# A change to a kernel

A Trainium2 kernel in raw Bass. Each change is traced through the code before it is run; then its result is given, and at the end why.

## The inputs

From the reference program:

~~~python
D_MODEL = 1024
BATCH = 1
SEQ = 512
DEPTH = 2
N_MIXERS = 2
EPS = 1e-6
SSM_EXPAND = 2
SSM_D_INNER = SSM_EXPAND * D_MODEL
SSM_HEAD_DIM = 64
SSM_HEADS = SSM_D_INNER // SSM_HEAD_DIM
SSM_GROUPS = 8
SSM_HEADS_PER_GROUP = SSM_HEADS // SSM_GROUPS
SSM_STATE = 128
SSM_CONV = 4
SSM_CHUNK = 128
SSM_BC_DIM = SSM_GROUPS * SSM_STATE
SSM_CONV_DIM = SSM_D_INNER + 2 * SSM_BC_DIM
SSM_IN_DIM = SSM_D_INNER + SSM_CONV_DIM + SSM_HEADS
ATT_HEAD_DIM = 64
ATT_Q_HEADS = D_MODEL // ATT_HEAD_DIM
ATT_KV_HEADS = 4
ATT_GQA = ATT_Q_HEADS // ATT_KV_HEADS
ATT_WIDTH = ATT_Q_HEADS * ATT_HEAD_DIM
ATT_KV_WIDTH = ATT_KV_HEADS * ATT_HEAD_DIM
ATT_IN_DIM = 2 * ATT_WIDTH + 2 * ATT_KV_WIDTH
WINDOW = 128
ATT_BLOCK = 128
ROPE_THETA = 500000.0
ROPE_DIM = ATT_HEAD_DIM // 4
N_SSM_LAYERS = (DEPTH + 1) // 2
N_ATT_LAYERS = DEPTH // 2
CHUNK = 64
D_CONV = D_MODEL // 2
N_CONV_GROUPS = 4
CONV_WIDTH = 31
D_POOL = D_MODEL // 2
POOL_WINDOWS = (2, 4, 8, 16)
HG_HEADS = 8
HG_DV = HG_DK
def setup_inputs(seed=0):
    out = dict(first_inputs(seed))
    for name, value in second_inputs(seed + 1).items():
        if name != "x":
            out[name + "_2"] = value
    return out
def setup_inputs(seed=0):
    import zlib
    import numpy as np
    out = dict(_drawn_inputs(seed))
    spreads = {}
    factors = {'att_sinks': 6.453,
     'cp_dw_b_2': 8.0,
     'cp_ln_g_2': 3.464,
     'cp_ln_b_2': 8.0,
     'cp_pool_scale_2': 2.769,
     'hg_gn_g_2': 3.843}
    for name, (base, spread) in spreads.items():
        noise = np.random.default_rng([zlib.crc32(name.encode()), seed]).standard_normal(out[name].shape)
        drawn = base * np.exp(spread * noise) if base else spread * noise
        out[name] = __import__('jax').numpy.asarray(drawn.astype(out[name].dtype))
    for name, factor in factors.items():
        out[name] = (out[name] * factor).astype(out[name].dtype)
    return out
~~~

## The kernel

This version passes the check below. Parts that the changes do not touch are left out, as marked.

~~~python
from contextlib import ExitStack
import concourse.bass as bass
import numpy as np
from concourse import mybir
ALU = mybir.AluOpType
ACT = mybir.ActivationFunctionType
AX = mybir.AxisListType
F32 = mybir.dt.float32
F32R = mybir.dt.float32r
I32 = mybir.dt.int32
U32 = mybir.dt.uint32
P = 128
L = 512
D = 1024
KT = D // P
NCH = L // P
EPS = 1e-6
SI = 2048
SH = 32
SG = 8
HPG = SH // SG
HD = 64
SB0, SC0, SDT0 = 2 * SI, 2 * SI + 1024, 2 * SI + 2048
TAPS = 4
KVH = 4
CW = 31
SHIFTS = 4
CB = P // SHIFTS
GW = L + CW + 1 - SHIFTS
POOLW = (2, 4, 8, 16)
HH = 8
LEVELS = (64, 32, 16, 8, 4, 2, 1)
HP = P // 2
DFF = 2816
FT = DFF // P
UC = 256
LEAD = {"ssm": 2, "att": 2, "cp": 2, "up0": 1, "hg": 1, "up1": 1}
HALVES = 4
# ... lines 39 to 45 stand in the diff
C_ID, C_CAUSAL, C_BAND, C_RESET, C_RC, C_INV, C_SIGN = 0, 128, 256, 512, 1024, 1088, 1089
C_N = 1090
PARTNER = [d + 8 if d < 8 else d - 8 if d < 16 else d for d in range(32)]
P_CONVW, P_DW = 0, 128
P_PRE, P_POST, P_CONVB, P_GATE, P_MIX, P_FFN, P_FINAL, P_GN = 256, 272, 288, 320, 336, 352, 368, 376
P_DWB, P_LNG, P_LNB, P_PSC, P_LB, P_SKIP = 384, 388, 392, 396, 400, 416
def shape_constants():
    i = np.arange(P)
    c = np.zeros((P, C_N), np.float32)
    c[:, C_ID:C_ID + P] = np.eye(P)
    c[:, C_CAUSAL:C_CAUSAL + P] = i[:, None] <= i[None, :]
    c[:, C_BAND:C_BAND + P] = np.where(i[None, :] > i[:, None], 0.0, NEG)
    c[:, C_BAND + P:C_BAND + 2 * P] = np.where(i[None, :] <= i[:, None], 0.0, NEG)
    c[:, C_SIGN] = [-1.0 if d % 64 < 8 else 1.0 for d in i]
    c[:, C_RESET:C_RESET + L] = np.arange(L)[None, :] % P != 0
    for g, w in enumerate(POOLW):
        c[:, C_RC + 16 * g:C_RC + 16 * g + 16] = 1.0 / np.minimum(np.arange(16) + 1, w)
    inv = np.float32(500000.0) ** (-np.arange(0, 16, 2, dtype=np.float32) / np.float32(16))
# ... lines 64 to 72 left out
PI_BELOW = 3.1415925
# ... lines 74 to 79 left out
class Unit:
    def __init__(self, w, pieces, k0, kt, tiles, first, last):
        self.w, self.pieces, self.k0, self.kt = w, pieces, k0, kt
        self.tiles, self.first, self.last = tiles, first, last
        self.cols = max(c + n for c, _, n in pieces)
# ... lines 85 to 96 left out
    whole = [(0, KT)]
# ... lines 98 to 134 left out
def build(nc, x, positions, pre_norm, post_norm, ssm_w_in, ssm_conv_w, ssm_conv_b, ssm_dt_bias,
          ssm_a_log, ssm_d, ssm_gate_norm, ssm_w_out, att_w_in, att_sinks, att_w_out, norm_mix,
# ... lines 137 to 177 left out
    with ExitStack() as ctx:
        def sb(name, shape, dt=F32):
            return ctx.enter_context(nc.sbuf_tensor(name, shape, dt))
        def sem(name):
            return ctx.enter_context(nc.semaphore(name))
        cst = sb("cst", [P, C_N])
# ... lines 184 to 196 left out
        rstd = sb("rstd", [P, L])
# ... lines 198 to 201 left out
        class Region:
            def __init__(self, at=0):
                self.at = at
            def take(self, name, shape, dt=F32):
                size = 4
                for d in shape[1:]:
                    size *= d
                t = nc.alloc_sbuf_tensor_at(name, shape, dt, offset=a0 + self.at)
                self.at += -(-size // 32) * 32
                assert self.at <= arena_bytes, (name, self.at)
                return t
        ident = cst[:, C_ID:C_ID + P]
        R = Region()
        xin = R.take("xin", [P, NCH, D])
        prow = R.take("prow", [P, 4, P])
        skip_raw = R.take("skip_raw", [16, 2])
        R = Region()
        y = R.take("m_y", [P, 16, L])
        after_y = R.at
        raw = R.take("m_raw", [P, 2, TAPS - 1 + L])
        xs = R.take("m_xs", [P, 2, 4, L])
        sz = R.take("m_sz", [P, 2, L])
        xdt = R.take("m_xdt", [P, NCH, HPG * HD])
        xde = R.take("m_xde", [P, NCH - 1, HPG * HD])
        Bt = R.take("m_Bt", [P, NCH - 1, P])
        cbm = R.take("m_cbm", [P, NCH, P])
        G = R.take("m_G", [P, HPG, L])
        EC = R.take("m_EC", [P, HPG, L])
        Hs = R.take("m_Hs", [P, NCH - 1, HPG * HD])
        cd = R.take("m_cd", [P, HPG, NCH])
        tokT = R.take("m_tokT", [P, 3, NCH, SH])
# ... lines 233 to 241 stand in the diff
        geps = R.take("m_geps", [P, L])
        R = Region()
        oh = R.take("a_oh", [P, KT, L], F32R)
        ol = R.take("a_ol", [P, KT, L], F32R)
        yo_a = nc.alloc_sbuf_tensor_at("a_yo", [P, KT, L], F32, offset=a0 + R.at)
        qraw = R.take("a_qraw", [P, 2, L])
        kvraw = R.take("a_kvraw", [P, L])
        qr = R.take("a_qr", [P, 2, 2, L])
        kd = R.take("a_kd", [P, 2, L])
        vt = R.take("a_vt", [P, 2, NCH, HD])
        rtmp = R.take("a_rtmp", [P, 2, L])
        sgate = R.take("a_sgate", [P, 2, 2, L])
        T = Region(R.at)
        pp = R.take("a_pp", [P, 2, 2, 2, UC])
        pT = R.take("a_pT", [P, 2, 2, 2, P])
        srow = R.take("a_srow", [P, 2, 24])
        sinks = R.take("a_sinks", [P, 16])
# ... lines 259 to 262 left out
        R = Region()
# ... lines 264 to 278 left out
        R = Region()
# ... lines 280 to 282 left out
        R = Region()
# ... lines 284 to 299 left out
        gp = [ctx.enter_context(nc.psum_tensor(f"gp{i}", [P, L], F32)) for i in range(4)]
        banks = ctx.enter_context(nc.psum_tensor("mp", [P, 4, L], F32))
        mp01 = banks[:, 0:2, :]
        mp = [banks[:, i, :] for i in range(4)]
# ... lines 304 to 309 left out
        bank_read = [sem(f"bank_read{i}") for i in range(4)]
# ... lines 311 to 316 left out
        norm_landed, par_landed, prm_turned, x_turned = (sem(s) for s in (
            "norm_landed", "par_landed", "prm_turned", "x_turned"))
# ... lines 319 to 322 left out
        dt_a, dt_v, dt_turned, tok_ready = (sem(s) for s in ("dt_act", "dt_vec", "dt_turned", "tok_ready"))
# ... lines 324 to 359 left out
        def tile_taken(eng, t):
            eng.wait_ge(bank_read[t % 4], t // 4 + 1)
# ... lines 362 to 382 left out
        def load_norms(eng):
            def rows(r0, n, src):
                eng.dma_start(prow[r0:r0 + n, 2, :], src).then_inc(norm_landed, 16)
# ... lines 386 to 391 left out
            rows(112, 8, final_g.rearrange("(t p) -> t p", p=P))
            rows(120, 8, hg_gn_g.rearrange("l (t p) -> (l t) p", p=P))
        def load_parameters(eng):
            def load(dst, src):
                eng.dma_start(dst, src).then_inc(par_landed, 16)
            def rows(s, r0, n, src):
                load(prow[r0:r0 + n, s, :], src)
            load(cst[:, C_ID + P:], shape_const[:, C_ID + P:])
            rows(0, 0, P, ssm_conv_w.rearrange("o k (t p) -> (o k t) p", p=P))
            for m in range(8):
                taps_of = cp_dw_w[0, m * SHIFTS:min((m + 1) * SHIFTS, CW), :].rearrange("k (r c) -> r k c", c=CB)
                n = CB * min(SHIFTS, CW - m * SHIFTS)
                load(prow[m * 16:(m + 1) * 16, 1, 0:n].rearrange("r (k c) -> r k c", c=CB), taps_of)
            load(prow[112:P, 1, P - CB:], cp_dw_w[0, CW - 1, :].rearrange("(r c) -> r c", c=CB))
            rows(3, 0, 4, cp_dw_b.rearrange("l (t p) -> (l t) p", p=P))
            rows(3, 4, 4, cp_ln_g.rearrange("l (t p) -> (l t) p", p=P))
            rows(3, 8, 4, cp_ln_b.rearrange("l (t p) -> (l t) p", p=P))
# ... lines 409 to 416 stand in the diff
                cols = slice(i * 2 * P, (i + 1) * 2 * P)
                sp.dma_start(xin[:, :, cols], x[0, :, cols].rearrange("(c p) d -> p c d", p=P)).then_inc(in_landed[i], 16)
            load_x(0)
            load_x(1)
            for q, (u, i) in enumerate(halves):
                un, s = units[u], q % HALVES
                if q == EARLY:
                    load_x(2)
                    load_x(3)
                if q == HALVES:
                    load_parameters(sp)
                if q >= HALVES:
                    if s < EARLY and q < 2 * HALVES:
                        sp.wait_ge(early_split, s + 1)
                    else:
                        sp.wait_ge(lo_landed[s], 16 * (q // HALVES - (s < EARLY)))
                ka, kb = rows_of(u, i)
                dst = stage[:, s, 0:(kb - ka) * un.cols].rearrange("p (k n) -> p k n", k=kb - ka)
                for c, n0, w in un.pieces:
                    src = un.w[(un.k0 + ka) * P:(un.k0 + kb) * P, n0:n0 + w].rearrange("(k p) n -> p k n", p=P)
                    sp.dma_start(dst[:, :, c:c + w], src).then_inc(landed[s], 16)
# ... lines 438 to 451 left out
        def _(pool):
            count = [0] * HALVES
            for q, (u, i) in enumerate(halves):
                un, s = units[u], q % HALVES
                ka, kb = rows_of(u, i)
                part = slice(0, (kb - ka) * un.cols)
# ... lines 458 to 465 left out
                pool.tensor_scalar(wh[:, s, part], stage[:, s, part], 1.0, 1.0, ALU.mult, ALU.mult).then_inc(hi_done, 1)
                if q < EARLY:
                    pool.wait_ge(hi_done, q + 1)
                    pool.tensor_tensor(wl[:, s, part], stage[:, s, part], wh[:, s, part].bitcast(F32),
                                       ALU.subtract).then_inc(early_split, 1)
                    continue
                pool.tensor_scalar(wl[:, s, part], stage[:, s, part], -1.0, 1.0, ALU.mult,
                                   ALU.mult).then_inc(neg_done, 1)
                pool.wait_ge(neg_done, q + 1 - EARLY)
                pool.dma_start(wl[:, s, part], stage[:, s, part], accum_op=ALU.add).then_inc(lo_landed[s], 16)
        @block.tensor
        def _(pe):
# ... lines 478 to 484 left out
            def weights_at(u, k):
                un, half = units[u], int(k >= units[u].kt // 2)
                ka, kb = rows_of(u, half)
                s, at = place[u, half] % HALVES, (k - ka) * un.cols
                return wh[:, s, at:at + un.cols], wl[:, s, at:at + un.cols]
            def granules(name, hi, lo, split, lead=0, after_first=None, ahead=None, sum_early=False, leave=0, parts=2):
                u0, u1, t0, _ = phases[name]
                u1 -= leave
                for k in range(KT if lead else 0):
# ... lines 494 to 498 left out
                    for u in range(u0, u0 + lead):
# ... lines 500 to 502 left out
                        for m, t in enumerate(units[u].tiles):
                            if k == 0 and t >= 4:
                                pe.wait_ge(bank_read[t % 4], t // 4)
                            cols = slice(m * P, (m + 1) * P)
                            bank = gp[t % 4]
                            pe.matmul(bank[:, :], wvh[:, cols], hi(k), start=(k == 0), stop=False)
                            pe.matmul(bank[:, :], wvl[:, cols], hi(k), start=False, stop=False)
                            mm = pe.matmul(bank[:, :], wvh[:, cols], lo(k), start=False, stop=(k == KT - 1))
# ... lines 511 to 518 left out
                for u in range(u0 + lead, u1):
                    un = units[u]
                    if len(un.tiles) > 2:
                        for half in range(2):
                            weights_whole(u, half)
                            ka, kb = rows_of(u, half)
                            for m, t in enumerate(un.tiles):
                                if half == 0 and un.first and t >= 4:
                                    pe.wait_ge(bank_read[t % 4], t // 4)
                                cols = slice(m * P, (m + 1) * P)
                                for k in range(ka, kb):
# ... lines 530 to 533 left out
                                    bank = gp[t % 4]
                                    pe.matmul(bank[:, :], wvh[:, cols], hi(kk), start=un.first and k == 0, stop=False)
                                    pe.matmul(bank[:, :], wvl[:, cols], hi(kk), start=False, stop=False)
                                    mm = pe.matmul(bank[:, :], wvh[:, cols], lo(kk), start=False,
# ... lines 538 to 544 left out
                    for m, t in enumerate(un.tiles):
                        bank = gp[t % 4]
                        if m == 0:
                            weights_whole(u, 0)
                        if un.first and t >= 4:
                            pe.wait_ge(bank_read[t % 4], t // 4)
                        for k in range(un.kt):
# ... lines 552 to 558 left out
                            cols = slice(m * P, (m + 1) * P)
# ... lines 560 to 562 left out
                            pe.matmul(bank[:, :], wvh[:, cols], hi(kk), start=start, stop=False)
                            pe.matmul(bank[:, :], wvl[:, cols], hi(kk), start=False, stop=False)
                            mm = pe.matmul(bank[:, :], wvh[:, cols], lo(kk), start=False, stop=stop)
# ... lines 566 to 586 left out
            def post_sum(i):
# ... lines 588 to 597 left out
                for c in range(NCH):
                    mm = pe.matmul(mp[2][:, c * P:(c + 1) * P], rstd[:, c:c + 1].to_broadcast([P, P]), ident,
                                   start=True, stop=True)
                mm.then_inc(post_spread, 1)
            def turn_x(k):
# ... lines 603 to 608 left out
                for c in range(NCH):
                    mm = pe.transpose(mp[1 + k % 2][:, c * P:(c + 1) * P], xin[:, c, k * P:(k + 1) * P], ident)
                mm.then_inc(x_turned, 1)
            def turn_rows(slots):
                for s in slots:
                    rows = 48 if s == 3 else P
                    mm = pe.transpose(mp[0][:, s * P:s * P + rows], prow[0:rows, s, :], ident[0:rows, 0:rows])
                mm.then_inc(prm_turned, 1)
            pe.wait_ge(const_landed, 16)
            for k in range(2):
                turn_x(k)
            pe.wait_ge(norm_landed, 16 * N_NORM)
            turn_rows((2,))
            turn_x(2)
            def mamba():
                gran = h_granules("ssm", "pre0", LEAD["ssm"], lambda: sum_squares(pre_round[0]),
                                  lambda k: turn_x(k + 3))
                run(gran, 6)
                pe.wait_ge(par_landed, 16 * N_PAR)
                pe.wait_ge(skip_ready, 1)
                pe.wait_ge(prm_ready, 1)
                turn_rows((0, 1, 3))
# ... lines 631 to 639 stand in the diff
                    for t in range(2):
                        pe.wait_ge(silu_done, 4 * g + t + 1)
                        if g:
                            pe.wait_ge(y_read, 2 * g)
                        for c in range(NCH):
                            mm = pe.transpose(mp[t][:, c * P:(c + 1) * P], xg[:, t, c * P:(c + 1) * P], ident)
                        mm.then_inc(xt_ready, 1)
                    pe.wait_ge(silu_done, 4 * g + 4)
                    if g:
                        pe.wait_ge(h_ready, g)
                    pe.wait_ge(tok_ready, 1)
                    for c in range(NCH - 1):
                        mm = pe.transpose(mp[2][:, c * P:(c + 1) * P], xg[:, 2, c * P:(c + 1) * P], ident)
                    mm.then_inc(bt_ready, 1)
                    for c in range(NCH):
                        s = slice(c * P, (c + 1) * P)
                        mm = pe.matmul(mp[3][:, s], xg[:, 2, s], xg[:, 3, s], start=True, stop=True)
                    mm.then_inc(cb_ready, 1)
                def spread(g, h):
# ... lines 659 to 666 left out
                    rows = slice(h % 2 * 2 * SH, (h % 2 + 1) * 2 * SH)
                    pe.matmul(mp[h % 2][:, :], pick[rows, hd:hd + 1].to_broadcast([2 * SH, P]), acs_hl[rows, :],
# ... lines 669 to 677 left out
                def y_tile(g, t):
# ... lines 679 to 682 left out
                    for c in range(NCH):
                        s = slice(c * P, (c + 1) * P)
# ... lines 685 to 726 left out
            def attention():
                gran = h_granules("att", "pre1", LEAD["att"], lambda: sum_squares(pre_round[1]), sum_early=True, parts=4)
                def turn_v(h):
# ... lines 730 to 732 left out
                    for c in range(NCH):
                        mm = pe.transpose(mp[2][:, c * P:(c + 1) * P], kvraw[:, c * P:(c + 1) * P], ident)
                    mm.then_inc(v_turned, 1)
                def scores(h, q):
# ... lines 737 to 741 left out
                    for b in range(2):
                        t, n = q // 2, 2 * (q % 2) + b
                        for j in range(2):
                            k0 = max(n - 1, 0) * P
                            w = (n + 1) * P - k0
                            rows = slice(j * HD, (j + 1) * HD)
# ... lines 748 to 751 left out
                def turn_p(h, i):
# ... lines 753 to 755 left out
                    for j in range(2):
                        for half in range(2):
                            if i % 4 or half:
                                mm = pe.transpose(mp[2][:, (2 * j + half) * P:(2 * j + half + 1) * P],
                                                  pp[:, i // 2 % 2, j, i % 2, half * P:(half + 1) * P], ident)
# ... lines 761 to 841 left out
            def last_tile():
                u0, t = phases["down1"][1] - 2, out_tile("down1", KT - 1)
                for half in range(2):
                    tokens = slice(half * UC, (half + 1) * UC)
                    bank = gp[(t + half) % 4]
                    pe.wait_ge(bank_read[(t + half) % 4], (t + half) // 4)
# ... lines 848 to 867 left out
            def hgrn():
                gran = h_granules("hg", "pre4", LEAD["hg"], lambda: sum_squares(pre_round[4]))
                def level(n, s):
# ... lines 871 to 881 left out
                    for c in range(NCH):
# ... lines 883 to 886 left out
                        for half in range(2):
                            rows = slice(half * HP, (half + 1) * HP)
# ... lines 889 to 898 left out
                def turn_k(n):
# ... lines 900 to 903 left out
                    for c in range(NCH - 1):
                        mm = pe.transpose(mp[2][:, c * P:(c + 1) * P], Ke[:, c, :], ident)
                    mm.then_inc(kt_turned, 1)
                def states(n):
# ... lines 908 to 911 left out
                    for c in range(NCH - 1):
                        cs = slice(c * P, (c + 1) * P)
                        mm = pe.matmul(mp[2][:, cs], Kt[:, c, :], hvt[:, b, j, cs], start=True, stop=True)
                    mm.then_inc(hst_ready, 1)
                def turn_v(p, j):
# ... lines 917 to 921 left out
                    for c in range(NCH):
                        mm = pe.transpose(mp[2][:, c * P:(c + 1) * P], hvt[:, p % 2, j, c * P:(c + 1) * P], ident)
                    mm.then_inc(vt_turned, 1)
                def output(n):
# ... lines 926 to 931 left out
                    for c in range(NCH):
                        cs = slice(c * P, (c + 1) * P)
# ... lines 934 to 968 left out
            def turn_out(k):
# ... lines 970 to 972 left out
                for c in range(NCH):
                    mm = pe.transpose(mp[k % 2][:, c * P:(c + 1) * P], val[:, k % 2, c * P:(c + 1) * P], ident)
                mm.then_inc(out_turned, 1)
            def turn_half(half):
                pe.wait_ge(value_ready, value0["out"] + KT + half)
                pe.wait_ge(out_copied, KT - 2 + half)
                for c in range(2):
                    at = (2 * half + c) * P
                    mm = pe.transpose(mp[1 - half][:, c * P:(c + 1) * P], val[:, 1, at:at + P], ident)
# ... lines 982 to 999 left out
        def _(act):
            steps = [0]
            def step(ins):
                ins.then_inc(act_step, 1)
                steps[0] += 1
                return steps[0]
            def after(n=None):
                act.wait_ge(act_step, steps[0] if n is None else n)
# ... lines 1008 to 1010 left out
            def square(r, k, src):
# ... lines 1012 to 1020 left out
                act.activation(dst, src, ACT.Square).then_inc(sq_ready, 1)
# ... lines 1022 to 1027 left out
            def take_rstd(r):
                load_ln()
                act.wait_ge(sum_ready, r + 1)
                inverse_root(mp[3], D, rstd[:, :]).then_inc(rstd_ready, 1)
            def post_norm_of(i, aside=None):
                for k in range(KT):
# ... lines 1034 to 1039 left out
                    square(post_round[i], k, gp[t % 4][:, :])
                act.wait_ge(sum_ready, post_round[i] + 1)
                if post_round[i] == own_eps:
                    ins = act.activation(root[:, 0:NCH], banks[:, :, 0], ACT.Sqrt, scale=1.0 / D)
                else:
                    ins = act.activation(root[:, 0:NCH], banks[:, :, 0], ACT.Sqrt, bias=eps_col[:, 0:1], scale=1.0 / D)
                ins.then_inc(post_root, 1)
# ... lines 1047 to 1062 left out
            act.dma_start(ident, shape_const[:, C_ID:C_ID + P]).then_inc(const_landed, 16)
# ... lines 1064 to 1068 left out
            def mamba():
                u, ab, e, w, lw = dtmp[0:5]
                act.wait_ge(par_landed, 16 * N_PAR)
                act.activation(hcol[:, 2:3], hcol[:, 1:2], ACT.Exp).then_inc(dt_a, 1)
                tile_taken(act, 0)
                act.activation(u[:, :], u[:, :], ACT.Identity, bias=hcol[:, 0:1]).then_inc(dt_read, 1)
# ... lines 1075 to 1077 left out
                act.activation(e[:, :], ab[:, :], ACT.Exp, scale=-1.0).then_inc(dt_a, 1)
                act.wait_ge(dt_v, 1)
                act.activation(lw[:, :], w[:, :], ACT.Ln).then_inc(dt_a, 1)
                act.wait_ge(dt_v, DT_V - 1)
                act.activation(dtmp[7][:, :], dtmp[7][:, :], ACT.Exp).then_inc(dt_a, 1)
# ... lines 1083 to 1108 left out
                def fall_within(g, h):
                    if h == 0 and g == 0:
                        act.wait_ge(tok_ready, 1)
                    for c in range(NCH):
                        s = slice(c * P, (c + 1) * P)
                        f = tokT[:, 0, c, HPG * g + h:HPG * g + h + 1]
                        ins = act.activation(G[:, h, s], mp[h % 2][:, s], ACT.Relu, bias=f, scale=-1.0)
                    ins.then_inc(seg_ready, 1)
# ... lines 1117 to 1167 left out
                act.dma_start(posi[:, :], positions[0:1, :].to_broadcast([P, L])).then_inc(posi_landed, 16)
                act.dma_start(sinks[:, :], att_sinks[0:1, :].to_broadcast([P, 16])).then_inc(posi_landed, 16)
# ... lines 1170 to 1276 left out
                def take(p, j):
                    if j in (2, 3):
                        v, f, done = hb[:, p % 2, j - 2, :], ACT.Sigmoid, fsig_ready
                    elif j >= 6:
                        v, f, done = hg[:, (2 * p + j - 6) % 3, :], ACT.Silu, hgate_ready
                    else:
                        return
                    tile_taken(act, t0 + 8 * p + j)
                    act.activation(v, v, f).then_inc(done, 1)
# ... lines 1286 to 1356 left out
            def last_norm():
# ... lines 1358 to 1366 left out
                for half in range(2):
                    tokens, rows = slice(half * UC, (half + 1) * UC), slice(2 * half, 2 * half + 2)
# ... lines 1369 to 1378 left out
                    act.activation(rows_out[:, c, :], rows_out[:, c, :], ACT.Copy,
                                   scale=rstd[:, c:c + 1]).then_inc(odd_ready, 1)
# ... lines 1381 to 1393 left out
        def _(dve):
            steps = [0]
            def step(ins):
                ins.then_inc(dve_step, 1)
                steps[0] += 1
                return steps[0]
            def after(n=None):
                dve.wait_ge(dve_step, steps[0] if n is None else n)
# ... lines 1402 to 1405 left out
            def low(n, hi, lo):
                dve.wait_ge(hi_ready, n + 1)
                dve.tensor_tensor(lo, val[:, n % 2, :], hi.bitcast(F32), ALU.subtract).then_inc(split_done, 1)
# ... lines 1409 to 1413 left out
            def low_of_x(v, k):
# ... lines 1415 to 1417 left out
                if v <= 2:
                    dve.wait_ge(hi_ready, n + 1)
                    dve.scalar_tensor_tensor(hl[:, k, :], xT[:, k, :], prm[:, col:col + 1], hh[:, k, :].bitcast(F32),
                                             ALU.mult, ALU.subtract).then_inc(split_done, 1)
# ... lines 1422 to 1425 left out
            def post_norm_of(i, yo):
                v = i + 1
                dve.wait_ge(post_root, i + 1)
                dve.reciprocal(rstd[:, 0:NCH], root[:, 0:NCH]).then_inc(rstd_ready, 1)
# ... lines 1430 to 1457 left out
            dve.wait_ge(par_landed, 16 * N_PAR)
            dve.tensor_copy(prow[32:48, 3, :].rearrange("t (j d) -> t j d", j=2),
                            skip_raw[:, :].unsqueeze(2).to_broadcast([16, 2, HD])).then_inc(skip_ready, 1)
            dve.wait_ge(rstd_ready, pre_round[0] + 1)
            def tables():
# ... lines 1463 to 1467 left out
                step(dve.tensor_scalar(posf[:, :], posf[:, :], cst[:, C_INV:C_INV + 1], None, ALU.mult))
                after()
                for dst, shift in ((sinT, 0.0), (cosT, 0.25)):
# ... lines 1471 to 1476 left out
                    src = posf
                    for c in parts:
                        step(dve.scalar_tensor_tensor(t1[:, :], t0[:, :], -c, src[:, :], ALU.mult, ALU.add))
                        after()
                        src = t1
# ... lines 1482 to 1484 left out
                    ins = dve.tensor_scalar(dst[:, :], t1[:, :], PI_BELOW, -PI_BELOW, ALU.min, ALU.max)
                    if shift:
                        ins.then_inc(trig_ready, 1)
                    else:
                        step(ins)
                        after()
                        step(dve.tensor_scalar(dst[:, :], dst[:, :], cst[:, C_SIGN:C_SIGN + 1], None, ALU.mult))
            def mamba():
                u, e, w, lw, a, dt, dx, co = (dtmp[0], dtmp[2], dtmp[3], dtmp[4], dtmp[5], dtmp[6],
                                              dtmp[8], dtmp[9])
                df = dtmp[7]
                step(dve.memset(raw[:, :, 0:TAPS - 1], 0.0))
                step(dve.memset(sqsum[:, :], 0.0))
                def take(g, j):
                    t, n = ssm0 + 6 * g + j, 4 * g + j
                    tile_whole(dve, t)
                    if j >= 4:
                        if g:
                            dve.wait_ge(yg_ready, 2 * g - 5 + j)
                        dst = sz[:, j - 4, :]
                    else:
                        if n >= 2:
                            dve.wait_ge(conv_done, n - 1)
# ... lines 1508 to 1514 stand in the diff
                step(dve.tensor_copy(prm[:, 0:2 * P], mp[0][:, 0:2 * P]))
                dve.tensor_copy(prm[:, 3 * P:432], mp[0][:, 3 * P:432]).then_inc(prm_ready, 1)
                dve.wait_ge(prm_ready, 2)
                dve.wait_ge(dt_a, 2)
                step(dve.tensor_scalar(hcol[:, 3:4], hcol[:, 2:3], -1.0, None, ALU.mult))
                dve.tensor_scalar(w[:, :], e[:, :], 1.0, None, ALU.add).then_inc(dt_v, 1)
                dve.wait_ge(dt_v, 1)
                step(dve.tensor_scalar(co[:, :], w[:, :], -1.0, None, ALU.add))
                step(dve.reciprocal(dx[:, :], w[:, :]))
                after()
                step(dve.tensor_tensor(co[:, :], e[:, :], co[:, :], ALU.subtract))
                after()
                step(dve.tensor_tensor(co[:, :], co[:, :], dx[:, :], ALU.mult))
                dve.wait_ge(dt_a, 3)
                after()
                step(dve.tensor_tensor(co[:, :], co[:, :], lw[:, :], ALU.add))
                after()
                step(dve.scalar_tensor_tensor(dt[:, :], u[:, :], 0.0, co[:, :], ALU.max, ALU.add))
# ... lines 1533 to 1552 stand in the diff
                    v = xs[:, g % 2, j, :]
                    for i in range(TAPS - 2, -1, -1):
                        col = P_CONVW + i * 32 + conv_tile(g, j)
                        ins = dve.scalar_tensor_tensor(v, raw[:, n % 2, i:i + L], prm[:, col:col + 1], v,
                                                       ALU.mult, ALU.add)
                        if i:
                            step(ins)
                            after()
                        else:
                            ins.then_inc(conv_done, 1)
                def scale_x(g, t):
                    dve.wait_ge(xt_ready, 2 * g + t + 1)
                    if t == 0 and g:
                        dve.wait_ge(y_ready, 2 * g)
                    src = mp[t][:, :].rearrange("p (c h d) -> p c h d", c=NCH, h=2)
                    for dst, i, n in ((xdt, 1, NCH), (xde, 2, NCH - 1)):
                        o = dst[:, :, t * P:(t + 1) * P].rearrange("p c (h d) -> p c h d", h=2)
                        f = tokT[:, i, 0:n, HPG * g + 2 * t:HPG * g + 2 * t + 2].unsqueeze(3).to_broadcast([P, n, 2, HD])
                        ins = dve.tensor_tensor(o, src[:, 0:n], f, ALU.mult)
                        if i == 1:
                            step(ins)
                    ins.then_inc(xt_read, 1)
                def mask_cb(g):
                    dve.wait_ge(cb_ready, g + 1)
                    m = cst[:, C_CAUSAL:C_CAUSAL + P].unsqueeze(1).to_broadcast([P, NCH, P])
# ... lines 1578 to 1588 left out
                def recur(g):
                    dve.wait_ge(st_ready, g + 1)
                    step(dve.tensor_copy(Hs[:, 0, :], mp[2][:, 0:256]))
                    for c in (1, 2):
                        after()
                        f = cd[:, :, c].unsqueeze(2).to_broadcast([P, HPG, HD])
# ... lines 1595 to 1597 left out
                        ins = dve.tensor_tensor(Hs[:, c, :], Hs[:, c, :],
                                                mp[2][:, 256:512] if c == 1 else mp[3][:, 0:256], ALU.add)
                        if c == 1:
                            step(ins)
                    ins.then_inc(h_ready, 1)
                def gate_y(g, t):
# ... lines 1604 to 1618 left out
                    ins = dve.tensor_tensor(sqsum[:, :], sqsum[:, :], sq[:, t, :], ALU.add)
                    if n < 15:
                        step(ins)
                        after()
                    else:
                        ins.then_inc(gate_sq, 1)
                def low_y(k):
                    dve.wait_ge(hi_ready, split0["y"] + k + 1)
                    dve.tensor_tensor(yl[:, k, :], y[:, k, :], (hh if k < KT else hl)[:, k % KT, :].bitcast(F32),
                                      ALU.subtract).then_inc(split_done, 1)
                for g in range(SG + 1):
                    p = g - 1
                    for slot in range(6):
# ... lines 1632 to 1644 left out
                                chunk_decay(p, 2)
                                chunk_decay(p, 3)
                                recur(p)
                                products(p, 2)
                                products(p, 3)
                            elif slot == 4:
                                if g == SG - 1:
                                    conv(g, 3)
                                gate_y(p, 0)
                            elif slot == 5:
                                gate_y(p, 1)
                        if g < SG and slot >= 4:
                            take(g, slot)
                        if g < SG and 1 <= slot <= (4 if g < SG - 1 else 3):
                            conv(g, slot - 1)
                        if g == 0 and slot == 5:
                            dve.wait_ge(dt_turned, 1)
# ... lines 1662 to 1667 stand in the diff
                                low_y(k)
                        if g == SG and slot:
                            for k in y_split[slot]:
                                low_y(k)
                for k in range(14, 16):
                    low_y(k)
                dve.wait_ge(gate_sum, 1)
                dve.tensor_scalar(geps[:, :], mp[3][:, :], EPS * (D / P) / SI, EPS * EPS * (D / P), ALU.mult,
                                  ALU.add).then_inc(gate_eps, 1)
                for k in range(KT):
                    t = out_tile("ssm_out", k)
                    dve.wait_ge(sq_ready, KT * post_round[0] + k + 1)
                    dve.tensor_copy(yo_m[:, k, :], gp[t % 4][:, :]).then_inc(bank_read[t % 4], 1)
                    if k == 0:
                        dve.wait_ge(gate_eps, 1)
                        dve.tensor_tensor(sqsum[:, :], sqsum[:, :], geps[:, :], ALU.add).then_inc(sq_added, 1)
                    add_square(dve, post_round[0], k)
# ... lines 1685 to 1687 left out
            def attention():
                def mask_scores(h, q):
# ... lines 1690 to 1693 left out
                    band = cst[:, C_BAND:C_BAND + UC]
                    src = mp01[:, :, :].rearrange("p j (b k) -> p j b k", b=2)
                    v, mx = pp[:, s, :, :, :], srow[:, s, 0:4]
                    if q % 2:
                        v, src = v.rearrange("p j b k -> p (j b) k"), src.rearrange("p j b k -> p (j b) k")
                        dve.tensor_tensor(v, src, band.unsqueeze(1).to_broadcast([P, 4, UC]),
# ... lines 1700 to 1702 left out
                    else:
                        step(dve.tensor_tensor(v[:, :, 0, P:], src[:, :, 0, P:],
                                               band[:, P:].unsqueeze(1).to_broadcast([P, 2, P]), ALU.add))
                        dve.tensor_tensor(v[:, :, 1, :], src[:, :, 1, :], band.unsqueeze(1).to_broadcast([P, 2, UC]),
# ... lines 1707 to 1712 left out
                    sk = sinks[:, HPG * h + 2 * t:HPG * h + 2 * t + 2].unsqueeze(2).to_broadcast([P, 2, 2])
# ... lines 1714 to 1718 left out
                    dve.tensor_tensor(four(8), sk, four(0), ALU.subtract).then_inc(m_ready, 1)
# ... lines 1720 to 1738 left out
                def take(h, j):
                    t = att_tile(h, j)
                    tile_whole(dve, t)
                    if h and j == 2:
                        dve.wait_ge(v_copied, h)
                    dst = qraw[:, j, :] if j < 2 else kvraw[:, :] if j == 2 else sgate[:, h % 2, j - 3, :]
                    dve.tensor_tensor(dst, gp[t % 4][:, :], rstd[:, :], ALU.mult).then_inc(bank_read[t % 4], 1)
                def rope(h, j):
                    rows = slice(0, P if j < 2 else HD)
                    src = qraw[rows, j, :] if j < 2 else kvraw[rows, :]
# ... lines 1749 to 1753 left out
                    shuffled = step(dve.stream_shuffle(rtmp[rows, 0, :], src, PARTNER))
                    step(dve.tensor_tensor(rtmp[rows, 1, :], src, cosT[rows, :], ALU.mult))
# ... lines 1756 to 1758 left out
                    ins = dve.tensor_tensor(dst, rtmp[rows, 0, :], rtmp[rows, 1, :], ALU.add)
                    if j == 1:
                        ins.then_inc(q1_ready, 1)
                    else:
                        step(ins)
# ... lines 1764 to 1815 left out
                for k in range(KT):
                    t = out_tile("att_out", k)
                    dve.wait_ge(sq_ready, KT * post_round[1] + k + 1)
                    dve.tensor_copy(yo_a[:, k, :], gp[t % 4][:, :]).then_inc(bank_read[t % 4], 1)
# ... lines 1820 to 1830 left out
            def add_to_x(name, v):
                for k in range(KT + (v != 6)):
                    if v == 6 and k == KT - 1:
                        add_square(dve, pre_round[v], k - 1)
                    elif k < KT:
                        t = out_tile(name, k)
                        tile_whole(dve, t)
                        dve.tensor_tensor(xT[:, k, :], gp[t % 4][:, :], xT[:, k, :], ALU.add).then_inc(bank_read[t % 4], 1)
# ... lines 1839 to 1847 left out
            def conv_setup():
                step(dve.memset(apad[:, :, 0:CW - 1], 0.0))
                step(dve.memset(apad[:, :, CW - 1 + L:], 0.0))
                step(dve.tensor_tensor(eye[:, :], ident[:, 0:CB], ident[:, CB:2 * CB], ALU.add))
                for b in (2, 3):
                    after()
                    step(dve.tensor_tensor(eye[:, :], eye[:, :], ident[:, b * CB:(b + 1) * CB], ALU.add))
                after()
                step(dve.memset(ub[:, :, 0:16], 0.0))
            def conv_pool():
                t0 = tiles_of("cp")[0]
                def tap_matrix(t):
                    cols = prm[:, P_DW:P_DW + P].rearrange("p (m r) -> p m r", m=8)[:, :, SHIFTS * t:SHIFTS * (t + 1)]
                    step(dve.tensor_tensor(taps[:, :, t, :, :],
                                           eye[:, :].unsqueeze(1).unsqueeze(1).to_broadcast([P, 8, SHIFTS, CB]),
                                           cols.unsqueeze(3).to_broadcast([P, 8, SHIFTS, CB]), ALU.mult))
                    after()
                    dve.memset(taps[P - CB:, 7, t, :, :], 0.0).then_inc(taps_ready, 1)
                def take(i):
                    half, j = i // 4, i % 2
                    if i >= 8:
                        dst = ub[:, i - 8, 16:]
                    elif i % 4 < 2:
                        dst = sig[:, j, :]
                    else:
                        dst = apad[:, 2 * half + j, CW - 1:CW - 1 + L]
                    tile_whole(dve, t0 + i)
                    dve.tensor_tensor(dst, gp[(t0 + i) % 4][:, :], rstd[:, :], ALU.mult).then_inc(bank_read[(t0 + i) % 4], 1)
# ... lines 1876 to 1882 left out
                def window(g):
                    tile_taken(dve, t0 + 8 + g)
                    src, w = ub[:, g, :], 1
                    while w < POOLW[g]:
                        dst = ws[:, 0 if w in (1, 4) else 1, :]
                        step(dve.tensor_tensor(dst[:, 2 * w - 1:], src[:, 2 * w - 1:], src[:, w - 1:16 + L - w], ALU.add))
                        after()
                        src, w = dst, 2 * w
                    d = window_out(g)
                    step(dve.tensor_scalar(d, src[:, 16:], 1.0 / w, None, ALU.mult))
                    after()
                    step(dve.tensor_tensor(d[:, 0:16], src[:, 16:32], cst[:, C_RC + 16 * g:C_RC + 16 * g + 16], ALU.mult))
                    after()
                    dve.tensor_tensor(d, d, ub[:, g, 16:], ALU.subtract).then_inc(window_ready, 1)
# ... lines 1897 to 1908 left out
                for g in range(4):
                    dve.wait_ge(hi_ready, n0 + g + 1)
                    dve.tensor_tensor(cl[:, 4 + g, :], ub[:, g, 16:], ch[:, 4 + g, :].bitcast(F32),
                                      ALU.subtract).then_inc(split_done, 1)
# ... lines 1913 to 1920 left out
                for t in range(4):
                    dve.wait_ge(hi_ready, n0 + 4 + t + 1)
                    dve.tensor_tensor(cl[:, t, :], acc[:, t, :], ch[:, t, :].bitcast(F32),
                                      ALU.subtract).then_inc(split_done, 1)
                add_to_x("cp_out", 3)
            def ffn(i, v):
                t0, n0 = tiles_of(f"up{i}")[0], split0[f"up{i}"]
                for n in range(FT // 2):
                    for j in range(2):
                        t = t0 + 4 * n + j
                        tile_whole(dve, t)
                        dve.tensor_tensor(sq[:, j, :], gp[t % 4][:, :], rstd[:, :], ALU.mult).then_inc(bank_read[t % 4], 1)
                    for j in range(2):
                        t = t0 + 4 * n + 2 + j
                        tile_whole(dve, t)
                        dve.tensor_tensor(value_slot(n0 + 2 * n + j), gp[t % 4][:, :], rstd[:, :],
                                          ALU.mult).then_inc(bank_read[t % 4], 1)
# ... lines 1938 to 1945 left out
            def hgrn():
# ... lines 1947 to 1950 left out
                step(dve.tensor_tensor(lbc[:, 0, :], l1, s0, ALU.subtract))
                dve.tensor_tensor(lbc[:, 1, :], l0, s0, ALU.subtract).then_inc(lb_diff, 1)
# ... lines 1953 to 1963 left out
                def take(p, j):
                    t, b = t0 + 8 * p + j, p % 2
                    tile_whole(dve, t)
                    if j < 6:
                        if p >= 2:
                            dve.wait_ge(ho_ready, 2 * (p - 1))
                        dst = (hq, hb, hvt)[j // 2][:, b, j % 2, :]
                    else:
                        dst = hg[:, (2 * p + j - 6) % 3, :]
                    dve.tensor_tensor(dst, gp[t % 4][:, :], rstd[:, :], ALU.mult).then_inc(bank_read[t % 4], 1)
# ... lines 1974 to 1979 left out
                def scan(p, j):
                    dve.wait_ge(ln_f, 2 * p + j + 1)
                    b = hb[:, p % 2, j, :]
                    dve.tensor_tensor_scan(b, cst[:, C_RESET:C_RESET + L], b, 0.0, ALU.mult, ALU.add).then_inc(hb_ready, 1)
# ... lines 1984 to 1986 left out
                def level_diff(m):
# ... lines 1988 to 1995 left out
                    ref = bl[:, :, w - 1:w].to_broadcast([P, L // (2 * w), w])
                    step(dve.tensor_tensor(xl, bl, ref, ALU.subtract))
                    dve.tensor_tensor(xr, ref, br, ALU.subtract).then_inc(diff_ready, 1)
# ... lines 1999 to 2008 left out
                def collect(m):
                    n, s = m // 8, m % 8
                    dve.wait_ge(lv_ready, m + 1)
                    if s == 0:
# ... lines 2013 to 2016 left out
                        lm = lmask[:, len(LEVELS) * HP:].unsqueeze(1).to_broadcast([P, NCH, P])
                        dst = SM[:, n % 2, :].rearrange("p (c t) -> p c t", c=NCH)
                        src = mp[m % 2][:, :].rearrange("p (c t) -> p c t", c=NCH)
                    else:
# ... lines 2021 to 2023 left out
                        lm = lm.unsqueeze(1).to_broadcast([P, NCH, HP // w, w])
                        dst = SM[:, n % 2, :].rearrange("p (c n k w) -> p c n k w", c=NCH, k=2, w=w)[:, :, :, 1, :]
                        src = mp[m % 2][:, 0:NCH * HP].rearrange("p (c n w) -> p c n w", c=NCH, w=w)
                    dve.copy_predicated(dst, lm.bitcast(U32), src).then_inc(lv_read, 1)
                def key_diff(n):
# ... lines 2029 to 2031 left out
                    dve.tensor_tensor(Ke[:, :, :], b[:, :, P - 1:P].to_broadcast([P, 3, P]), b,
                                      ALU.subtract).then_inc(ke_diff, 1)
# ... lines 2034 to 2105 left out
            for half in range(2):
                t, col = out_tile("down1", KT - 1), P_FINAL + KT - 1
                tokens, rows = slice(half * UC, (half + 1) * UC), slice(2 * half, 2 * half + 2)
                dve.wait_ge(last_half, half + 1)
                dve.tensor_tensor(xT[:, KT - 1, tokens], gp[(t + half) % 4][:, 0:UC], xT[:, KT - 1, tokens],
# ... lines 2111 to 2116 left out
                dve.reciprocal(rstd[:, rows], root[:, rows]).then_inc(rstd_ready, 1)
                dve.wait_ge(rstd_ready, pre_round[6] + 1 + half)
                c = 2 * half
                dve.tensor_scalar(rows_out[:, c, :], rows_out[:, c, :], rstd[:, c:c + 1], None,
                                  ALU.mult).then_inc(even_ready, 1)
INPUTS = ["x", "positions", "pre_norm", "post_norm", "ssm_w_in", "ssm_conv_w", "ssm_conv_b", "ssm_dt_bias",
          "ssm_a_log", "ssm_d", "ssm_gate_norm", "ssm_w_out", "att_w_in", "att_sinks", "att_w_out",
# ... lines 2124 to 2142 left out
~~~

## The check

Each version is built for the chip and then run in the instruction-level simulator with its race detector on. The run must end, and the outputs must be finite and agree with the reference within bounds. A version can fail by a data race, a semaphore race, a deadlock, NaN or inf, wrong values, a read of memory that it has not written, or a refusal by the build. The simulator fills memory that was never written with NaN and refuses most reads of bytes that still belong to an earlier tile.

## Change 1, to the kernel above

~~~diff
--- before.py
+++ after.py
@@ -39,7 +39,7 @@
 HALF = KT * UC // 2
 NEG = -1.0e30
 MAGIC = 1.5 * 2.0 ** 23
-N_PAR = 19
+N_PAR = 25
 N_NORM = 8
 EARLY = 2
 DT_V = 3
@@ -233,9 +233,10 @@
         acs_hl = R.take("m_acs_hl", [P, L], F32R)
         pick = R.take("m_pick", [P, SH], F32R)
         R = Region(after_y - 12 * 2048)
-        dtmp = [R.take(f"m_dt{i}", [SH, L]) for i in range(10)]
-        acs = R.take("m_acs", [SH, L])
-        hcol = R.take("m_hcol", [SH, 4])
+        dtmp = [R.take(f"m_dt{i}", [P, P]) for i in range(10)]
+        acs = R.take("m_acs", [P, P])
+        acs_parts = R.take("m_acs_parts", [P, 2, P], F32R)
+        hcol = Region(after_y - 2048).take("m_hcol", [P, 4])
         yl = nc.alloc_sbuf_tensor_at("m_yl", [P, 16, L], F32R, offset=a0)
         R = Region(after_y)
         yo_m = R.take("m_yo", [P, KT, L])
@@ -409,8 +410,9 @@
             rows(3, 12, 4, cp_pool_scale.rearrange("l (t p) -> (l t) p", p=P))
             rows(3, 16, 16, hg_lb_logits.rearrange("l (t p) -> (l t) p", p=P))
             load(skip_raw[:, :], ssm_d.rearrange("o (t j) -> (o t) j", j=2))
-            load(hcol[:, 0:1], ssm_dt_bias.rearrange("o h -> h o"))
-            load(hcol[:, 1:2], ssm_a_log.rearrange("o h -> h o"))
+            for c in range(NCH):
+                load(hcol[c * SH:(c + 1) * SH, 0:1], ssm_dt_bias.rearrange("o h -> h o"))
+                load(hcol[c * SH:(c + 1) * SH, 1:2], ssm_a_log.rearrange("o h -> h o"))
         @block.sync
         def _(sp):
             def load_x(i):
@@ -631,9 +633,7 @@
                 def turn_dt():
                     pe.wait_ge(dt_v, DT_V)
                     for i, src in enumerate((acs, dtmp[6], dtmp[8])):
-                        for c in range(NCH):
-                            mm = pe.transpose(mp[2][:, (i * NCH + c) * SH:(i * NCH + c + 1) * SH],
-                                              src[:, c * P:(c + 1) * P], ident[0:SH, 0:SH])
+                        mm = pe.transpose(mp[2][:, i * P:(i + 1) * P], src[:, :], ident)
                     mm.then_inc(dt_turned, 1)
                 def turn_and_cb(g):
                     xg = xs[:, g % 2]
@@ -1508,7 +1508,12 @@
                         dst = raw[:, n % 2, TAPS - 1:]
                     dve.tensor_tensor(dst, gp[t % 4][:, :], rstd[:, :], ALU.mult).then_inc(bank_read[t % 4], 1)
                 tile_whole(dve, 0)
-                dve.tensor_tensor(u[:, :], gp[0][0:SH, :], rstd[0:SH, :], ALU.mult).then_inc(bank_read[0], 1)
+                for c in range(NCH):
+                    cols = slice(c * P, (c + 1) * P)
+                    ins = dve.tensor_tensor(u[c * SH:(c + 1) * SH, :], gp[0][0:SH, cols], rstd[0:SH, cols], ALU.mult)
+                    if c < NCH - 1:
+                        step(ins)
+                ins.then_inc(bank_read[0], 1)
                 take(0, 0)
                 take(0, 1)
                 dve.wait_ge(prm_turned, 2)
@@ -1533,20 +1538,21 @@
                 after()
                 step(dve.tensor_scalar(a[:, :], dt[:, :], hcol[:, 3:4], None, ALU.mult))
                 after()
-                step(dve.tensor_tensor_scan(acs[:, :], cst[0:SH, C_RESET:C_RESET + L], a[:, :], 0.0,
-                                            ALU.mult, ALU.add))
+                step(dve.tensor_tensor_scan(acs[:, :], cst[:, C_RESET:C_RESET + P], a[:, :], 0.0, ALU.mult, ALU.add))
                 after()
+                dve.tensor_scalar(df[:, :], acs[:, :], -1.0, acs[:, P - 1:P], ALU.mult, ALU.add).then_inc(dt_v, 1)
+                step(dve.tensor_copy(acs_parts[:, 0, :], acs[:, :]))
+                after()
+                step(dve.tensor_tensor(acs_parts[:, 1, :], acs[:, :], acs_parts[:, 0, :].bitcast(F32), ALU.subtract))
+                dve.wait_ge(dt_a, 4)
+                dve.tensor_tensor(dx[:, :], df[:, :], dt[:, :], ALU.mult).then_inc(dt_v, 1)
                 for part in range(4):
                     step(dve.tensor_copy(pick[part * SH:(part + 1) * SH, :], ident[0:SH, 0:SH]))
-                step(dve.tensor_copy(acs_hl[0:SH, :], acs[:, :]))
                 after()
-                step(dve.tensor_tensor(acs_hl[SH:2 * SH, :], acs[:, :], acs_hl[0:SH, :].bitcast(F32), ALU.subtract))
-                acs3 = acs[:, :].rearrange("h (c l) -> h c l", c=NCH)
-                dve.tensor_tensor(df[:, :].rearrange("h (c l) -> h c l", c=NCH),
-                                  acs3[:, :, P - 1:P].to_broadcast([SH, NCH, P]), acs3,
-                                  ALU.subtract).then_inc(dt_v, 1)
-                dve.wait_ge(dt_a, 4)
-                dve.tensor_tensor(dx[:, :], df[:, :], dt[:, :], ALU.mult).then_inc(dt_v, 1)
+                for part in range(2):
+                    for c in range(NCH):
+                        step(dve.tensor_copy(acs_hl[part * SH:(part + 1) * SH, c * P:(c + 1) * P],
+                                             acs_parts[c * SH:(c + 1) * SH, part, :].bitcast(F32)))
                 def conv(g, j):
                     n = 4 * g + j
                     dve.wait_ge(tap_ready, n + 1)
@@ -1662,6 +1668,7 @@
                             dve.tensor_copy(tokT[:, :, :, :].rearrange("p i c h -> p (i c h)"),
                                             mp[2][:, 0:3 * NCH * SH]).then_inc(tok_ready, 1)
                             dve.wait_ge(tok_ready, 1)
+                            after()
                             dve.tensor_copy(acs_hl[2 * SH:, :], acs_hl[0:2 * SH, :]).then_inc(spread_rows, 1)
                         if g == SG - 1 and slot == 5:
                             for k in y_split[0]:
~~~

### Trace

1. Hunks, in order.
 - `N_PAR` goes from 19 to 25.
 - `dtmp[0..9]` and `acs` become [128, 128], `acs_parts` [P, 2, P] F32R is new, and `hcol` becomes [P, 4] at `after_y - 2048`.
 - The `hcol` loads become 8 DMAs on `par_landed`.
 - `turn_dt` issues 3 full transposes into `mp[2]`, then `dt_turned`.
 - `u` is written by 4 DVE ops from `gp[0]` and `rstd`, and `bank_read[0]` sits on the last.
 - The scan, `df`, `dx`, `pick` and `acs_hl` block is reordered, with 8 copies from `acs_parts`.
 - One `after()` is added before the `spread_rows` copy.

2. Does `N_PAR` match the DMAs? The loads are `cst` 1, conv weights 1, the loop over m 8, the last tap row 1, `cp_dw_b`/`cp_ln_g`/`cp_ln_b` 3, pool scale 1, lower bound 1, and `skip_raw` 1, giving 17. The new loop adds 2 × 4 = 8, giving 25. PE, ACT and DVE all wait on `16 * N_PAR` = 400, the full sum, so no partial completion can satisfy it.

3. Addresses. `y` is 16·512·4 = 32768 bytes, so `after_y` is 32768.
 - The region starts at 8192. Ten buffers of 512 end at 13312, `acs` at 13824, and `acs_parts` (1024 bytes) at 14848.
 - `hcol` is at 30720, the same byte as before (8192 + 11·2048), now on 128 partitions.
 - The first tenants are `xin` 0..16384, `prow` 16384..18432 and `skip_raw` to 18464. The `hcol` DMA touches none of them.
 - The new buffers do lie over `xin`.

4. Can a DVE write to `dtmp[0]` at 8192 overtake a PE read of `xin`? The first write follows `tile_whole(dve, 0)`. Tile 0 is a lead tile whose last matmul is at k = 7. The `turn_x(k + 3)` calls are passed as the `ahead` work of the same granules, so turn 7 is issued at k = 4. The Trainium skill (TensorE page) states that matmuls complete in program order, and a transpose is one. Reads of `xin` are therefore finished. ACT writes its `dtmp` buffers only after `tile_taken(act, 0)`, which is later still.

5. The end of life of these bytes. They are y tiles 4 to 7 (8192/2048 = 4), and `hcol` is tile 15. `gate_y(2, 0)` is the first to write tile 4. DVE waited `dt_turned` at g = 0, slot 5, which covers the PE reads of `acs`, `dtmp[6]` and `dtmp[8]`. The last ACT use of a temp is its Exp on `dtmp[7]`, behind `dt_a` 4. The `acs_parts` reads are `step`ped and the added `after()` waits for them. Nothing remains open at g = 2.

6. The four `u` ops. For c = 0 the output is partitions 0..31 with columns 0..127; c = 2 gives 64..95 with 256..383; c = 3 gives 96..127 with 384..511. Inputs are PSUM `gp[0][0:32]` and SBUF `rstd[0:32]`, so there is one PSUM tensor input and one SBUF one, with no quadrant mismatch between SBUF inputs. The output starts in another quadrant, as the `pick` copies already do from `ident[0:SH]`. All 128 partitions of `u` are written.

7. Is `bank_read[0]` on the fourth op enough for ACT, which reads all of `u`? The first three increment only `dve_step`. The Trainium skill calls the Vector queue strict FIFO and describes the next op as starting after the pipeline empties, but warns that this does not make a direct same-engine read-after-write safe. Here the reader is another engine, behind the completion of the last op. The three earlier ops cover equal 128-column extents and must retire before the fourth. `scale_x` uses this same form: its first product is `step`ped and `xt_read` sits on the second, though both read the bank being released. The order holds.

8. Scalars and shapes. `hcol[:, 0:1]`, `[:, 1:2]`, `[:, 2:3]` and `[:, 3:4]` cover 128 partitions; row c·32+h holds head h, because each quadrant is loaded. ACT lines 1075 to 1077 are left out; every printed ACT op on a `dtmp` buffer uses `[:, :]`.

9. Scan. `cst[:, C_RESET:C_RESET + P]` is 0 at column 0 and 1 in columns 1..127, so each partition scans one chunk. The old scan reset at 0, 128, 256 and 384, giving the same sums. All partitions of `cst` are loaded before `par_landed` completes.

10. `df` = `acs * -1.0 + acs[:, P-1:P]`. The negation is exact, so the value equals the former difference. An immediate with a pointer scalar is a legal pair, and `after()` stands between the scan and this read.

11. `dt_v` and `dt_a` by hand. `w` gives 1. `df` gives 2 = `DT_V - 1`, ACT then exponentiates `dtmp[7]` and gives `dt_a` 4. DVE waits 4, and `dx` gives `dt_v` 3. PE waits 3 and reads `acs`, `dtmp[6]` and `dtmp[8]`, the first two complete behind earlier `after()` calls. No cycle: ACT needs only `df`, issued before DVE waits.

12. `acs_parts`. Part 0 is written, `after()`, then part 1 = `acs` minus part 0 with both inputs starting at partition 0. After the `pick` steps, `after()` covers part 1 before the copies. For part 0, c = 0, rows 0..31 go to columns 0..127. For part 1, c = 3, rows 96..127 go to `acs_hl[32:64, 384:512]`. Each value was already F32R, so writing it again through `bitcast(F32)` into F32R does not change it.

13. Transposes: `mp[2]` column i·128 + c·32 + h equals the old (i·4 + c)·32 + h. `tokT` still takes 384 columns, and a full `ident` fits 128 rows.

14. The moved write: `acs_hl` rows 0..63 were written before `dt_v` reached 3 and now come after. Could PE's `spread(0, 0)` read them early? The waits in lines 659 to 666 are left out. `turn_and_cb(0)` writes `mp[0]` and `mp[1]` with no wait on a previous reader when g = 0, so a spread into `mp[h % 2]` belongs after it on PE. That function contains `pe.wait_ge(tok_ready, 1)`. DVE's `tok_ready` copy comes after the eight copies, with `conv(0, 0..3)` and its `after()` calls between them. So rows 0..63 and `pick` are complete by then. Rows 64..127 come from the copy that signals `spread_rows`, now behind `after()`.

15. Weighing. Counts, addresses, layout and arithmetic all close. The riskiest new access is PE's read of the late-written `acs_hl`; `pe.wait_ge(tok_ready, 1)` in `turn_and_cb` closes it, with the unseen head of `spread` as the residual doubt. A smaller doubt is ACT's read of all four `u` quarters. The forecast is that the version passes; if it fails, a race on `acs_hl` would be the likeliest form.

Verdict before the run: it passes the check (chance of passing: 87 in 100).

### Result

The version passed the check. It also gave the right result on a Trainium2 chip.

## Why change 1 passed

A near version failed with a data race:

~~~text
RaceCondition: Single-core race (core 0)
WRITE(m_hcol_79) without proper synchronization with prior op WRITE(xin_49) that updates in_landed2 to 16, but this WRITE only waited on in_landed2 >= 0. Both are SDMA packets (numbered per (queue, engine) ring, over the whole run, in the order their producers registered them): prior is packets on HWDGE queue of SP (qSPDynamicHW) engines 0,1,2,3,4,5,6,7,8,9,10,11,12,13,14,15 (#5 on engine 0); current is packets on HWDGE queue of SP (qSPDynamicHW) engines 0,1,2,3,4,5,6,7,8,9,10,11,12,13,14,15 (#27 on engine 0): the two DMAs spray these bytes over their engines differently (or the simulator does [cut]
[cut]
~~~

From that version to this one:

~~~diff
--- before.py
+++ after.py
@@ -237,5 +237,5 @@
         acs = R.take("m_acs", [P, P])
         acs_parts = R.take("m_acs_parts", [P, 2, P], F32R)
-        hcol = R.take("m_hcol", [P, 4])
+        hcol = Region(after_y - 2048).take("m_hcol", [P, 4])
         yl = nc.alloc_sbuf_tensor_at("m_yl", [P, 16, L], F32R, offset=a0)
         R = Region(after_y)
~~~

The easiest place to break was the address of `hcol`, the one buffer of this group that SP fills by DMA early. `load_parameters(sp)` runs at `q == HALVES`. `load_x(2)` is issued at `q == EARLY`, and the printed SP code has no wait on `in_landed` between them. The Trainium skill's DMA page says two DMAs on one queue are not ordered; only the completion semaphore orders them.

With the temporaries shrunk, a plain `R.take("m_hcol", [P, 4])` lands at 8192 + 10·512 + 512 + 1024 = 14848. `xin` covers 0 to 16384, 4096 bytes per chunk. Byte 14848 is chunk 3, column 640, inside columns 512 to 767 of `load_x(2)`. The near version's message names exactly this: `WRITE(m_hcol_79)` against `WRITE(xin_49)` with `in_landed2 >= 0`.

`hcol = Region(after_y - 2048).take("m_hcol", [P, 4])` puts it at 32768 - 2048 = 30720, its old address, above `xin`, `prow` (to 18432) and `skip_raw` (to 18464). `dtmp`, `acs` and `acs_parts` still overlap `xin`, but engines write them, after `tile_whole(dve, 0)` or later waits.

The trace in hindsight. Step 3 decided it: it recounted 14848 and 30720 and found that "the `hcol` DMA touches none of them". It did not say what the missing order between SP's DMAs would do at 14848, and step 15 ranked `acs_hl` as the riskiest access instead. Step 4 rested on the unprinted `h_granules` for when `turn_x` is issued, step 5 on the unprinted body of `gate_y`, step 8 on unseen ACT lines, and step 14 inferred PE order because the head of `spread` is left out. The passing run settles the doubts about `acs_hl` and the four parts of `u` for the checker; the chip run gave the right result, which does not by itself prove every order.

To carry over. When temporaries shrink in an overlaid arena, recompute the address of each DMA-filled buffer packed after them and check it against buffers that earlier DMAs fill; issue on the same queue does not order the two writes.
